# A change to a kernel

A Trainium2 kernel in raw Bass. Each change is traced through the code before it is run; then its result is given, and at the end why.

## The inputs

From the reference program:

~~~python
D_MODEL = 1024
BATCH = 1
SEQ = 128
DEPTH = 4
DEC_BATCH = 1
DEC_SEQ = 128
PAST_LEN = 128
GRID_W = 64
MIXER_KINDS = ('attn', 'mlstm', 'gla')
N_MIXERS = 3
EPS = 1e-6
ATT_HEADS = 16
ATT_KV_HEADS = 4
ATT_GROUP = ATT_HEADS // ATT_KV_HEADS
HEAD_DIM = D_MODEL // ATT_HEADS
WINDOW = 128
Q_BLOCK = 128
ROPE_BASE = 10000.0
MLSTM_HEADS = 8
MLSTM_DK = D_MODEL // MLSTM_HEADS
MLSTM_DV = 2 * D_MODEL // MLSTM_HEADS
MLSTM_CHUNK = 64
CONV_W = 3
GLA_HEADS = 4
GLA_DK = D_MODEL // 2 // GLA_HEADS
GLA_DV = D_MODEL // GLA_HEADS
GLA_GATE_RANK = 16
GLA_TAU = 16.0
GLA_CHUNK = 16
N_EXPERTS = 16
N_GROUPS = 4
EXPERTS_PER_GROUP = N_EXPERTS // N_GROUPS
TOP_K = 2
D_EXPERT = D_MODEL // 2
kernel_name = 'hybrid_dit_attn_mlstm_gla_moe_step'
~~~

The reference program's inputs, by name, type and shape:

~~~text
x_prompt: float32 [1, 128, 1024]
x_sample: float32 [1, 128, 1024]
cache_k_0: float32 [1, 128, 4, 64]
cache_v_0: float32 [1, 128, 4, 64]
state_mlstm_C_1: float32 [1, 2, 8, 256, 128]
state_mlstm_n_1: float32 [1, 2, 8, 128]
state_mlstm_m_1: float32 [1, 2, 8]
state_gla_S_2: float32 [1, 2, 4, 128, 256]
cache_k_3: float32 [1, 128, 4, 64]
cache_v_3: float32 [1, 128, 4, 64]
c: float32 [1, 1024]
c_ctx: float32 [1024]
w_mod: float32 [4, 1024, 6144]
b_mod: float32 [4, 6144]
norm1_g: float32 [4, 1024]
norm2_g: float32 [4, 1024]
final_g: float32 [1024]
router_w: float32 [1024, 16]
router_b: float32 [16]
moe_wg: float32 [4, 16, 1024, 512]
moe_wu: float32 [4, 16, 1024, 512]
moe_wd: float32 [4, 16, 512, 1024]
attn0_w_qkv: float32 [1024, 1536]
attn0_sink: float32 [16]
attn0_w_o: float32 [1024, 1024]
mlstm1_w_in: float32 [1024, 6176]
mlstm1_b_gates: float32 [32]
mlstm1_conv: float32 [3, 2048]
mlstm1_norm_g: float32 [2048]
mlstm1_w_out: float32 [2048, 1024]
gla2_w_in: float32 [1024, 3072]
gla2_w_a1: float32 [2, 1024, 16]
gla2_w_a2: float32 [2, 16, 512]
gla2_b_a: float32 [2, 512]
gla2_norm_g: float32 [1024]
gla2_w_out: float32 [1024, 1024]
attn3_w_qkv: float32 [1024, 1536]
attn3_sink: float32 [16]
attn3_w_o: float32 [1024, 1024]
~~~

## The kernel

This version passes the check below. Parts that the changes do not touch are left out, as marked.

~~~python
from contextlib import ExitStack
import numpy as np
import concourse.bass as bass
from concourse import mybir
F32 = mybir.dt.float32
I32 = mybir.dt.int32
BF16 = mybir.dt.bfloat16
ALU = mybir.AluOpType
ACT = mybir.ActivationFunctionType
AX = mybir.AxisListType
P = 128
D = 1024
T = 128
N2 = 2 * T
# ... lines 15 to 17 left out
HEADS, KV, HD = 16, 4, 64
# ... lines 19 to 21 left out
FE = 512
# ... lines 23 to 28 left out
def constants():
# ... lines 30 to 40 left out
    half, nf = HD // 2, HD // 4
    inv = 10000.0 ** (-np.arange(nf, dtype=np.float32) / np.float32(nf))
    f = i % HD
    pos = np.where(f[:, None] < half, (i // 64)[None, :], (i % 64)[None, :]).astype(np.float32)
# ... lines 45 to 48 left out
    for m in range(P):
        if m % half < nf:
# ... lines 51 to 148 left out
STEP = {name: (sem, i + 1) for sem, names in STEPS.items() for i, name in enumerate(names)}
def program(nc, I, O):
    with ExitStack() as ctx:
# ... lines 152 to 154 left out
        def S(name):
            name = STEP[name][0] if name in STEP else name
            if name not in sems:
                sems[name] = ctx.enter_context(nc.semaphore(name))
            return sems[name]
        PS = ctx.enter_context(nc.psum_tensor("PS", [P, 8, 512], F32))
# ... lines 161 to 203 left out
        def bank(b, lo=0, hi=512):
            return PS[:, b, lo:hi]
# ... lines 206 to 213 left out
        BANKS = ((4, 5), (6, 7))
# ... lines 215 to 219 left out
        SG = ar(4096, FE)
        HID = ar(4608, FE)
        HTS = ar(5120, FE // P, P)
# ... lines 223 to 289 left out
        def serial(eng):
            count = {}
            def run(ins, sem):
                sem = STEP[sem][0] if sem in STEP else sem
                ins.then_inc(S(sem), 1)
                count[sem] = count.get(sem, 0) + 1
                eng.wait_ge(S(sem), count[sem])
            return run
        def wait(eng, sem, v):
            if not isinstance(v, int) or v > 0:
                eng.wait_ge(S(sem), v)
# ... lines 301 to 314 left out
        def used(n):
            kind, l, c = CHUNKS[n]
            a = l // 3
            return {"mod": lambda: ("mod_rows", 12 * l + c + 1),
# ... lines 319 to 328 left out
                    "wd": lambda: ("down", 2 * (NPAIR * l + c % NPAIR) + 2)}[kind]()
# ... lines 330 to 359 left out
        def _(sp):
# ... lines 361 to 404 left out
            sp.wait_ge(S("down"), 2 * NPAIR * DEPTH)
# ... lines 406 to 448 left out
        def _(act):
            run = serial(act)
            A = nc.scalar.activation
            def load(dst, src, sem):
                act.dma_start(dst, src).then_inc(S(sem), 16)
# ... lines 454 to 544 left out
            def mlstm():
# ... lines 546 to 620 left out
                def root(half):
                    run(A(mRT[:, :, 4 * half:4 * half + 4], mSS[:, :, 4 * half:4 * half + 4], ACT.Sqrt, bias=c_("eps"), scale=1.0 / MDV), "l_root")
                def scaled(half):
                    act.wait_ge(S("l_rn"), half + 1)
                    for h in range(4 * half, 4 * half + 4):
# ... lines 626 to 662 left out
            def gla():
# ... lines 664 to 708 left out
                def root(half):
                    run(A(gRT[:, :, 2 * half:2 * half + 2], gSS[:, :, 2 * half:2 * half + 2], ACT.Sqrt, bias=c_("eps"), scale=1.0 / GDV), f"g_root{half}")
                def scaled(half):
                    after(act, f"g_rn{half}")
                    for s in range(2):
                        run(A(gZ[:, s, 2 * half], bank(2 * half, GDV * s, GDV * s + GDV), ACT.Copy, scale=gRN[:, s, 2 * half:2 * half + 1]), "g_za")
# ... lines 715 to 724 left out
            def moe(l):
# ... lines 726 to 734 left out
                def evac(dst, src, func, sem, value):
                    A(dst, src, func).then_inc(S(sem), 1)
                    act.wait_ge(S(sem), value)
# ... lines 738 to 740 left out
                def pair(n, par, more=True, first=False):
                    here = BANKS[par]
# ... lines 743 to 745 left out
                    evac(SG, bank(here[0]), ACT.Silu, "silu", n + 1)
                    if more:
                        wts(n + 1, 1 - par, here[1])
                    for j in range(2):
                        act.wait_ge(S("down"), 2 * n + j + 1)
                        evac(YS[:, 512 * j:512 * j + 512], bank(here[j]), ACT.Copy, "ys", 2 * n + j + 1)
# ... lines 752 to 763 left out
                with act.If(nx > 0):
                    with act.Fori(0, nx) as i:
                        act.wait_ge(S("x_t"), x_step(before, i, "x_up"))
                        evac(SG[:, 0:256], bank(6, 0, 256), ACT.Silu, "x_a", x_step(before, i, "x_silu"))
# ... lines 768 to 787 left out
        def _(pe):
            mm, tp = pe.matmul, pe.transpose
            def group(out, pairs, sem=None, first=True, final=True):
# ... lines 791 to 793 left out
                if sem:
                    ins.then_inc(S(sem), 1)
# ... lines 796 to 842 left out
            def attention(a, l):
# ... lines 844 to 854 left out
                def query(m, half):
                    w = landed(pe, POS["qkv", l, m // 4])
                    if half == 0 and m >= 2:
                        pe.wait_ge(S("a_rope"), 8 * a + m - 1)
                    for k in range(4 * half, 4 * half + 4):
                        ins = mm(bank(5 + m % 2, 0, N2), w[:, k, P * (m % 4):P * (m % 4) + P], H[:, k], start=(k == 0), stop=(k == KD - 1))
                    if half:
# ... lines 862 to 950 left out
            def out_proj(sem, base, n0, src, r, begun=0):
                for c in range(2):
                    w = landed(pe, n0 + c)
                    for m in range(4 * c, 4 * c + 4):
# ... lines 955 to 957 left out
                        group(bank(m % 4, 0, N2), list(zip(tile(w, m % 4), [src[:, k] for k in range(KD)]))[k0:], sem, first=(k0 == 0))
            def mlstm():
# ... lines 960 to 990 left out
                def columns():
                    rows = [mRM[0:40, 0, 0:T], mRM[0:40, 0, T:N2], mEM[0:40, 0:T], mEM[0:40, T:N2], mSC[0:40, T:N2], mROW[0:40, 2, 0:T]]
                    after(pe, "l_rowexp")
                    for i, row in enumerate(rows):
                        tp(bank(6, 40 * i, 40 * i + 40), row, ident[0:40, 0:40])
# ... lines 996 to 1071 left out
                def turn_z(half):
                    for u in range(4):
                        if half:
                            pe.wait_ge(S("l_hn"), 2 * u + 2)
                        h = 4 * half + u
# ... lines 1077 to 1123 left out
            def gla():
# ... lines 1125 to 1211 left out
                def turn_back(half):
                    pe.wait_ge(S("g_za"), 2 * half + 2)
                    pe.wait_ge(S("g_zv"), 2 * half + 2)
                    for h in (2 * half, 2 * half + 1):
# ... lines 1216 to 1219 left out
                turn_scores(0)
                turn_scores(1)
                s0 = landed(pe, POS["s0", 2, 0])
                pe.wait_ge(S("g_qxm"), 2)
                pe.wait_ge(S("g_s_sb"), 2)
                output(0)
                output(1)
                mod_cols(3)
                output(2)
                output(3)
                turn_back(0)
                state(2, 0)
                state(3, 1)
                pe.wait_ge(S("mod"), mod_done(3))
                turn_back(1)
                w = landed(pe, POS["gout", 2, 0])
                for r in range(2):
                    pe.wait_ge(S("g_on"), 4 * r + 4)
                    for m in ((2, 3, 0, 1), (0, 1, 2, 3))[r]:
                        if r == 0 and m == 0:
                            pe.wait_ge(S("g_s_sb"), 4)
                        ins = group(bank(m, 0, N2), [(w[:, k, P * m:P * m + P], gOG[:, k]) for k in range(4 * r, 4 * r + 4)], None, first=(r == 0), final=(r == 1))
                        if r:
                            ins.then_inc(S("g_y"), 1)
                w = landed(pe, POS["gout", 2, 1])
                for m in range(4):
                    pe.wait_ge(S("x"), KD * 5 + m + 1)
                    group(bank(m, 0, N2), zip(tile(w, m), [gOG[:, k] for k in range(KD)]), "g_y")
            def moe(l):
                n0 = POS["wg", l, 0]
                n = 2 * l + 1
                if l == 0:
                    pe.wait_ge(S("load_g"), 16 * 8)
                for k in range(KD):
                    h_ready(n, k)
                    for s in range(2):
                        ins = mm(bank(4 + s, 0, NE), H[:, k, T * s:T * s + T], RW[:, k], start=(k == 0), stop=(k == KD - 1))
                ins.then_inc(S("logit"), 1)
                for s in range(2):
                    for c in range(2):
                        for k in range(4 * c, 4 * c + 4):
                            ins = tp(bank(2 * s + c, P * (k % 4), P * (k % 4) + P), H[:, k, T * s:T * s + T], ident)
                        ins.then_inc(S("ht"), 1)
                warm(WARM[2])
                pe.wait_ge(S("routed"), l + 1)
                M = RT[:, 384:416].rearrange("p (s e) -> p s e", s=2)
                mm(bank(5, 0, NE), c_("lt"), M[:, 0], start=True, stop=True)
                mm(bank(5, NE, 2 * NE), c_("lt"), M[:, 1], start=True, stop=False)
                mm(bank(5, NE, 2 * NE), ones, M[:, 0], start=False, stop=True)
                mm(PS[0:1, 5, 32:48], ones[:, 0:1], M[:, 0], start=True, stop=False)
                mm(PS[0:1, 5, 32:48], ones[:, 0:1], M[:, 1], start=False, stop=True).then_inc(S("rank"), 1)
                pe.wait_ge(S("ht_sb"), 4 * (l + 1))
                def pick(out, rows, onehot, first, final):
                    return mm(out, rows, onehot, start=first, stop=final, skip_group_check=True)
                def gather(banks, sem):
                    for k in range(KD):
                        for s in range(2):
                            ins = pick(bank(banks[k // 4], P * (k % 4), P * (k % 4) + P), HT[:, s, P * k:P * k + P],
                                       PB[:, s].rearrange("p e t -> p (e t)"), s == 0, s == 1)
                        if k in (3, 7):
                            ins.then_inc(S(sem), 1)
                def turn_x(banks, par, sem):
                    for k in range(KD):
                        ins = tp(bank(banks[k // 4], P * (k % 4), P * (k % 4) + P), HT[:, par, P * k:P * k + P], ident)
                        if k in (3, 7):
                            ins.then_inc(S(sem), 1)
                def slot_id():
                    pe.wait_ge(S("onehot"), 2 * (l + 1))
                    for p in range(1, NPAIR):
                        for s in range(2):
                            ins = mm(bank(3, p, p + 1), OH[:, s, p].rearrange("t y n -> t (y n)"), TID[:, s:s + 1], start=(s == 0), stop=(s == 1))
                    ins.then_inc(S("slot_id"), 1)
                def turn_w(b, sem):
                    for s in range(2):
                        ins = tp(bank(b, T * s, T * s + T), WB[:, s].rearrange("p e t -> p (e t)"), ident)
                    ins.then_inc(S(sem), 1)
                def up(ws, b, sem, ready=None):
                    for k in range(KD):
                        if ready is not None and k == KD // 2:
                            pe.wait_ge(S("xg"), ready)
# ... lines 1300 to 1309 stand in the diff
                            ins = mm(PS[64 * e:64 * e + 64, b, :], HTS[:, f, 64 * e:64 * e + 64], w[:, f, 512 * j:512 * j + 512], start=(f == 0), stop=(f == 3))
                    return ins
                def scatter(par, sem=None, first=False, ts=range(8)):
                    for t in ts:
                        ins = pick(bank(t // 2, N2 * (t % 2), N2 * (t % 2) + N2), YS[:, P * t:P * t + P], WTS[:, par, 0:N2],
                                   first and t % 2 == 0, True)
                        if sem and t % 2:
                            ins.then_inc(S(sem), 1)
                def pair(n, par, i, first=False, more=True):
                    here, there = BANKS[par], BANKS[1 - par]
                    pe.wait_ge(S("xg"), 2 * n + 1)
                    def turned_rows():
                        pe.wait_ge(S(f"slot_rows{1 - par}"), 8 * i + (48 * l + 8 if par else 64 * l + 16))
                        turn_x(there, 1 - par, "gather")
                    for g in range(2):
                        ws = [landed(pe, n0 + 6 * i + 2 * g + e) for e in range(2)]
                        up(ws, here[g], "up", 2 * n + 2 if g == 0 else None)
                        if first and g == 0:
                            slot_id()
                        if not first and g == 0:
                            if i == 1:
                                pe.wait_ge(S("idx"), l + 1)
                            pe.wait_ge(S("ys"), 2 * n)
# ... lines 1333 to 1348 stand in the diff
                    if first:
                        turned_rows()
                    down(ws, 1, here[1], (2, 3)).then_inc(S("down"), 1)
                q0 = NPAIR * l
                warm(WARM[3])
                pe.wait_ge(S("pw"), 36 * l + 4)
                gather(BANKS[1], "gather")
                pe.wait_ge(S("pw"), 36 * l + 8)
                turn_w(2, "turn_w")
                pair(q0, 0, 0, first=True)
                for i in range(1, NPAIR):
                    pair(q0 + i, i % 2, i, more=(i + 1 < NPAIR))
                pe.wait_ge(S("ys"), 2 * (q0 + 8))
                scatter(1, "scatter")
                pe.wait_ge(S("table"), l + 1)
                nx = pe.value_load(EXI[0:1, 16:17], min_val=0, max_val=8)
                before = pe.value_load(EXI[0:1, 17:18], min_val=1, max_val=64)
                with pe.If(nx > 0):
                    with pe.Fori(0, nx) as i:
                        pe.wait_ge(S("back"), 32 * (l + 1))
                        pe.wait_ge(S("x_v"), x_step(before, i, "x_pw"))
                        for k in range(KD):
                            for s in range(2):
                                ins = pick(bank(4, 64 * k, 64 * k + 64), HT[:, s, P * k:P * k + P], PB[:, s, 0], s == 0, s == 1)
                        ins.then_inc(S("x_t"), 1)
                        turn_w(5, "x_t")
                        pe.wait_ge(S("x_v"), x_step(before, i, "x_xg"))
                        for j, w in enumerate(("wg", "wu")):
                            pe.wait_ge(S(f"x_landed{j}"), 16 * before + 16 * i)
                            w = slot_view(w, SLOT[n0 + 39 + j])
                            for k in range(KD):
                                for y in range(2):
                                    ins = mm(PS[64 * y:64 * y + 64, 6 + j, 0:256], XG[:, k, 64 * y:64 * y + 64], w[:, k, 256 * y:256 * y + 256], start=(k == 0), stop=(k == KD - 1))
                            ins.then_inc(S("x_t"), 1)
                        pe.wait_ge(S("x_v"), x_step(before, i, "x_hid"))
                        for f in range(2):
                            ins = tp(bank(4, P * f, P * f + P), HID[:, P * f:P * f + P], ident)
                        ins.then_inc(S("x_t"), 1)
                        pe.wait_ge(S("x_v"), x_step(before, i, "x_hts"))
                        pe.wait_ge(S("x_landed2"), 16 * before + 16 * i)
                        wd = slot_view("wd", SLOT[n0 + 41])
                        for f in range(4):
                            for c in range(2):
                                ins = mm(PS[64 * c:64 * c + 64, 5, :], HTS[:, f % 2, 64 * (f // 2):64 * (f // 2) + 64], wd[:, f, 512 * c:512 * c + 512], start=(f == 0), stop=(f == 3))
                        ins.then_inc(S("x_down"), 1)
                        pe.wait_ge(S("scatter"), 4 * (l + 1))
                        pe.wait_ge(S("x_a"), x_step(before, i, "x_ys"))
                        for t in range(4):
                            for c in range(2):
                                ins = pick(bank(2 * c + t // 2, N2 * (t % 2), N2 * (t % 2) + N2), YS[64 * c:64 * c + 64, P * t:P * t + P], WTS[64 * c:64 * c + 64, 0, 0:N2], False, True)
                        ins.then_inc(S("x_scatter"), 1)
            pe.wait_ge(S("x"), 8)
            for c in range(4):
                if c == 2:
                    sumsq(0)
                mod_rows(0, c)
            mod_cols(0)
            for l in range(DEPTH):
                if l:
                    sumsq(2 * l)
                    warm(WARM[0])
                (lambda: attention(l // 3, l), mlstm, gla)[l % 3]()
                sumsq(2 * l + 1)
                warm(WARM[1])
                pe.wait_ge(S("x"), KD * (2 * l + 2))
                moe(l)
            for k in range(KD):
                pe.wait_ge(S("x"), KD * 2 * DEPTH + k + 1)
                for s in range(2):
                    ins = tp(bank(4 + 2 * s + k // 4, P * (k % 4), P * (k % 4) + P), X[:, k, T * s:T * s + T], ident)
                    if k % 4 == 3:
                        ins.then_inc(S("yT"), 1)
        @block.vector
        def _(v):
            run = serial(v)
            tt, ts, stt = v.tensor_tensor, v.tensor_scalar, v.scalar_tensor_tensor
            run(v.memset(PT, 0.0), "zero_rows")
            v.nop().then_inc(S("x_v"), 9)
            after(v, "prmT")
            run(v.tensor_copy(PRM[:, :], bank(4, 0, NPR)), "prm")
# ... lines 1429 to 1461 left out
            def residual(sem, base, l, vec, src, each=1):
                for m in range(KD):
                    v.wait_ge(S(sem), base + m // each + 1)
# ... lines 1465 to 1520 left out
            def mlstm():
# ... lines 1522 to 1604 left out
                def scale(half):
                    v.wait_ge(S("l_root"), half + 1)
                    run(v.reciprocal(mRN[:, :, 4 * half:4 * half + 4], mRT[:, :, 4 * half:4 * half + 4]), "l_rn")
                    for h in range(4 * half, 4 * half + 4):
                        run(ts(mZ[1][:, h], mZ[1][:, h], mRN[:, 1, h:h + 1], None, ALU.mult), "l_zs1")
                def gated(half):
                    for m in range(8 * half, 8 * half + 8):
# ... lines 1612 to 1634 left out
            def gla():
# ... lines 1636 to 1700 left out
                mods(3)
                def scaled(half):
                    h = 2 * half + 1
                    after(v, f"g_root{half}")
                    run(v.reciprocal(gRN[:, :, 2 * half:2 * half + 2], gRT[:, :, 2 * half:2 * half + 2]), f"g_rn{half}")
                    for s in range(2):
                        run(ts(gZ[:, s, h], bank(h, GDV * s, GDV * s + GDV), gRN[:, s, h:h + 1], None, ALU.mult), "g_zv")
                def gated(half):
                    for m in range(4 * half, 4 * half + 4):
                        v.wait_ge(S("g_zt"), m // 2 + 1)
                        run(stt(gOG[:, m], bank(4 + m // 2, N2 * (m % 2), N2 * (m % 2) + N2), prm("gg", 1, m), gR[:, m], ALU.mult, ALU.mult), "g_on")
                after(v, "g_gate")
                scaled(0)
                scaled(1)
                gated(0)
                gated(1)
                residual("g_y", 0, 2, 2, lambda m: bank(m % 4, 0, N2))
            def moe(l):
                def two(at, n=NE):
                    return RT[:, at:at + 2 * n].rearrange("p (s e) -> p s e", s=2)
                def flat(at, n):
                    return RT[:, at:at + n]
                def go(ins, sem="dve"):
                    run(ins, sem)
                sc, sel, M, cmb, rk = two(256), two(288), two(384), two(416), two(448)
                v.wait_ge(S("score"), l + 1)
                go(tt(sel, sc, mid(RB[:, :], 2), ALU.add))
                def beaten(at, src):
                    c = RT[:, at:at + 32 * src.shape[1]].rearrange("p (g i j) -> p g i j", g=src.shape[1], i=4)
                    rows, other = last(src, 4), src.unsqueeze(2).broadcast_to([P, src.shape[1], 4, 4])
                    first = c_("first").rearrange("p (i j) -> p i j", i=4).unsqueeze(1).broadcast_to([P, src.shape[1], 4, 4])
                    go(tt(c[:, :, :, 4:8], other, rows, ALU.is_equal))
                    go(tt(c[:, :, :, 0:4], other, rows, ALU.is_gt))
                    go(tt(c[:, :, :, 4:8], c[:, :, :, 4:8], first, ALU.mult))
                    return c
                g4 = RT[:, 288:320].rearrange("p (g e) -> p g e", e=EPG)
                n4, m4, v4 = [RT[:, at:at + 32].rearrange("p (g e) -> p g e", e=EPG) for at in (512, 544, 576)]
                go(v.tensor_reduce(n4, beaten(928, g4), AX.X, ALU.add))
                go(stt(v4, n4, 1.5, g4, ALU.is_lt, ALU.mult))
                go(ts(m4, n4, 1.5, None, ALU.is_lt))
                gs, ng = flat(608, 8).rearrange("p (s g) -> p s g", s=2), flat(616, 8).rearrange("p (s g) -> p s g", s=2)
                go(v.tensor_reduce(flat(608, 8), v4, AX.X, ALU.add))
                go(v.tensor_reduce(ng, beaten(1184, gs), AX.X, ALU.add))
                go(stt(RT[:, 384:416].rearrange("p (g e) -> p g e", e=EPG), last(flat(616, 8), EPG), 0.5, m4, ALU.is_lt, ALU.mult), "routed")
                go(tt(cmb, M, sc, ALU.mult))
                ws = flat(800, 2)
                go(v.tensor_reduce(ws, cmb, AX.X, ALU.add))
                go(v.reciprocal(ws, ws))
                go(tt(cmb, cmb, last(ws, NE), ALU.mult))
                v.wait_ge(S("rank"), l + 1)
                go(stt(rk, bank(5, 0, 2 * NE).rearrange("p (s e) -> p s e", s=2), 1.0, M, ALU.add, ALU.mult))
                cnt = RT[0:1, 804:820]
                go(v.tensor_copy(cnt, PS[0:1, 5, 32:48]))
                S1 = c_("slot1")
                def slots(e, s, y, lo, weighted):
                    r, c = [t[:, s, e:e + 1] if isinstance(e, int) else t[:, s, bass.ds(e, 1)] for t in (rk, cmb)]
                    if weighted:
                        return ts(WB[:, s, y], lo, r, c, ALU.is_equal, ALU.mult)
                    return ts(PB[:, s, y], lo, r, None, ALU.is_equal)
                def weights(p, n):
                    wait(v, "turn_w", n)
                    for j in range(4):
                        slots(p + NPAIR * (j // 2), j % 2, j // 2, S1[:, 0:SLOTS], True).then_inc(S("pw"), 1)
                    v.wait_ge(S("pw"), 4 * n + (4 * l + 8))
                def onehot(s):
                    e = rk[:, s].rearrange("t (y p) -> t p y", y=2)[:, 1:NPAIR]
                    at = S1[:, 0:SLOTS].unsqueeze(1).unsqueeze(1).broadcast_to([P, NPAIR - 1, 2, SLOTS])
                    go(tt(OH[:, s, 1:NPAIR], at, last(e, SLOTS), ALU.is_equal), "onehot")
                def copy(dst, src, sem, value):
                    v.tensor_copy(dst, src).then_inc(S(sem), 1)
                    v.wait_ge(S(sem), value)
                def by_k(hid):
                    return hid.rearrange("s (k q) -> s q k", k=FE // P)
                def row(x):
                    return x.rearrange("s (q k) -> s q k", k=FE // P)
                def xg(n, banks):
                    for j in range(2):
                        v.wait_ge(S("gather"), 2 * n + j + 1)
                        copy(XG[:, 4 * j:4 * j + 4], bank(banks[j]).rearrange("p (k t) -> p k t", k=4), "xg", 2 * n + j + 1)
                def pair(n, par, more=True):
# ... lines 1781 to 1790 stand in the diff
                for j in range(4):
                    slots(NPAIR * (j // 2), j % 2, j // 2, S1[:, 0:SLOTS], False).then_inc(S("pw"), 1)
                v.wait_ge(S("pw"), 36 * l + 4)
                weights(0, n0)
                xg(n0, BANKS[1])
                weights(1, n0 + 1)
                onehot(0)
                onehot(1)
                fl, cu = RT[0:1, 832:880], RT[0:1, 880:928]
                for b in range(3):
                    go(ts(RT[0:1, 832 + 16 * b:848 + 16 * b], cnt, 64.0 * (b + 1), None, ALU.is_gt), "dve")
                go(v.tensor_tensor_scan(cu, ones[0:1, 0:48], fl, 0.0, ALU.mult, ALU.add), "dve")
                go(tt(fl, fl, cu, ALU.mult), "dve")
                eq = RT[0:1, 1024:1408].rearrange("p (j i) -> p j i", j=8)
                ec = RT[0:1, 1408:1792].rearrange("p (j i) -> p j i", j=8)
                go(tt(eq, mid(fl, 8), last(c_("j1")[0:1], 48), ALU.is_equal), "dve")
                fx = RT[0:1, 1792:1816]
                for j, code in enumerate(("code_e", "code_b")):
                    go(tt(ec, eq, mid(c_(code)[0:1], 8), ALU.mult), "dve")
                    go(v.tensor_reduce(fx[:, 8 * j:8 * j + 8], ec, AX.X, ALU.add), "dve")
                go(v.tensor_copy(fx[:, 16:17], cu[:, 47:48]), "dve")
                cum = sm(632, 8)[0:1, 0:1]
                if l == 0:
                    go(v.memset(cum, 0.0), "dve")
                go(ts(fx[:, 17:18], cum, 1.0, None, ALU.add), "dve")
                go(tt(cum, cum, cu[:, 47:48], ALU.add), "dve")
                go(v.tensor_copy(EXI[0:1, 0:18], fx[:, 0:18]), "table")
                v.wait_ge(S("slot_id"), l + 1)
                idf = RT[:, 480:480 + NPAIR - 1]
                go(ts(idf, bank(3, 1, NPAIR), -1.0, 2.0 * P, ALU.mult, ALU.add))
                go(v.tensor_copy(IDX[:, 1:NPAIR], idf), "idx")
                pair(n0, 0)
                weights(2, n0 + 2)
                pair(n0 + 1, 1)
                weights(3, n0 + 3)
                with v.Fori(1, NPAIR // 2 - 1) as i:
                    pair(2 * i + n0, 0)
                    weights(2 * i + 2, 2 * i + (n0 + 2))
                    pair(2 * i + (n0 + 1), 1)
                    weights(2 * i + 3, 2 * i + (n0 + 3))
                pair(n0 + 6, 0)
                pair(n0 + 7, 1, False)
                nx = v.value_load(EXI[0:1, 16:17], min_val=0, max_val=8)
                before = v.value_load(EXI[0:1, 17:18], min_val=1, max_val=64)
                with v.If(nx > 0):
                    with v.Fori(0, nx) as i:
                        e = v.value_load(EXI[0:1, bass.ds(i, 1)], min_val=0, max_val=NE - 1)
                        lo = v.value_load(EXI[0:1, bass.ds(i + 8, 1)], min_val=64, max_val=192)
                        v.wait_ge(S("x_scatter"), before + i)
                        at = S1[:, bass.ds(lo, SLOTS)]
                        for j in range(4):
                            if j < 2:
                                ins = slots(e, j, 0, at, False)
                            else:
                                r, c = [t[:, j - 2, bass.ds(e, 1)] for t in (rk, cmb)]
                                ins = ts(WB[:, j - 2], mid(at, 2), r, c, ALU.is_equal, ALU.mult)
                            ins.then_inc(S("x_v"), 1)
                            v.wait_ge(S("x_v"), x_step(before, i, "x_p") + (j + 1))
                        v.wait_ge(S("x_t"), x_step(before, i, "x_gather"))
                        for j, (sem, count) in enumerate((("x_v", x_step(before, i, "x_wts")), ("x_v", x_step(before, i, "x_half")))):
                            copy(XG[:, 4 * j:4 * j + 4].rearrange("p k (y t) -> p k y t", y=2), bank(4, 256 * j, 256 * j + 256).rearrange("p (k t) -> p k t", k=4).unsqueeze(2).broadcast_to([P, 4, 2, 64]), sem, count)
                        v.wait_ge(S("x_t"), x_step(before, i, "x_turn_w"))
                        copy(WTS[:, 0, 0:N2], bank(5, 0, N2), "x_v", x_step(before, i, "x_xg"))
                        v.wait_ge(S("x_t"), x_step(before, i, "x_up2"))
                        v.wait_ge(S("x_a"), x_step(before, i, "x_silu"))
                        tt(HID[:, 0:256], SG[:, 0:256], bank(7, 0, 256), ALU.mult).then_inc(S("x_v"), 1)
                        v.wait_ge(S("x_v"), x_step(before, i, "x_hid"))
                        v.wait_ge(S("x_t"), x_step(before, i, "x_turn_h"))
                        copy(HTS[:, 0:2], bank(4, 0, 256).rearrange("p (f t) -> p f t", f=2), "x_v", x_step(before, i, "x_hts"))
                v.wait_ge(S("x_scatter"), before + nx)
                residual("scatter", 4 * l, l, 5, lambda m: bank(m // 2, N2 * (m % 2), N2 * (m % 2) + N2), each=2)
            for l in range(DEPTH):
                norm(2 * l, l, 0)
                wait(v, "back", 32 * l)
                (lambda: attention(l // 3, l), mlstm, gla)[l % 3]()
                norm(2 * l + 1, l, 3)
                moe(l)
            after(v, "y_sq3")
            run(tt(YSS[:, :, 0], YSS[:, :, 0], YSS[:, :, 1], ALU.add), "y_sum")
            after(v, "y_root")
# ... lines 1871 to 1890 left out
    I = {k[3:]: nc.dram_tensor(k, a.shape, F32, kind="ExternalInput").ap() for k, a in arrays.items()}
# ... lines 1892 to 1895 left out
~~~

## The check

Each version is built for the chip and then run in the instruction-level simulator with its race detector on. The run must end, and the outputs must be finite and agree with the reference within bounds. A version can fail by a data race, a semaphore race, a deadlock, NaN or inf, wrong values, a read of memory that it has not written, or a refusal by the build. The simulator fills memory that was never written with NaN and refuses most reads of bytes that still belong to an earlier tile.

## Change 1, to the kernel above

~~~diff
--- before.py
+++ after.py
@@ -1300,10 +1300,13 @@
                         for e, w in enumerate(ws):
                             ins = mm(PS[64 * e:64 * e + 64, b, :], XG[:, k, 64 * e:64 * e + 64], w[:, k], start=(k == 0), stop=(k == KD - 1))
                     ins.then_inc(S(sem), 1)
-                def turn_h(b, sem):
+                def turn_h(n, b, sem):
                     for f in range(4):
+                        if f % 2 == 0:
+                            pe.wait_ge(S("hid"), 2 * n + f // 2 + 1)
                         ins = tp(bank(b, P * f, P * f + P), HID[:, P * f:P * f + P], ident)
-                    ins.then_inc(S(sem), 1)
+                        if f % 2:
+                            ins.then_inc(S(sem), 1)
                 def down(ws, j, b, fs=range(4)):
                     for f in fs:
                         for e, w in enumerate(ws):
@@ -1333,16 +1336,17 @@
                             scatter(1 - par, first=(i == 1), ts=range(6))
                     if more and not first:
                         turned_rows()
-                    pe.wait_ge(S("hid"), n + 1)
-                    turn_h(here[0], "turn_h")
+                    turn_h(n, here[0], "turn_h")
                     if not first:
                         scatter(1 - par, first=(i == 1), ts=range(6, 8))
                     if more:
                         pe.wait_ge(S("pw"), 4 * n + (4 * l + 12))
                         turn_w(here[1], "turn_w")
-                    pe.wait_ge(S("hts"), n + 1)
+                    pe.wait_ge(S("hts"), 2 * n + 1)
                     ws = [landed(pe, n0 + 6 * i + 4 + e) for e in range(2)]
-                    down(ws, 0, here[0]).then_inc(S("down"), 1)
+                    down(ws, 0, here[0], (0, 1))
+                    pe.wait_ge(S("hts"), 2 * n + 2)
+                    down(ws, 0, here[0], (2, 3)).then_inc(S("down"), 1)
                     if more:
                         pe.wait_ge(S("wts"), n + 2)
                     down(ws, 1, here[1], (0, 1))
@@ -1781,10 +1785,12 @@
                     here, there = BANKS[par], BANKS[1 - par]
                     v.wait_ge(S("up"), 2 * n + 2)
                     v.wait_ge(S("silu"), n + 1)
-                    tt(by_k(HID), row(SG), row(bank(here[1])), ALU.mult).then_inc(S("hid"), 1)
-                    v.wait_ge(S("hid"), n + 1)
-                    v.wait_ge(S("turn_h"), n + 1)
-                    copy(HTS, bank(here[0]).rearrange("p (f t) -> p f t", f=4), "hts", n + 1)
+                    for j in range(2):
+                        half = [t[:, :, 2 * j:2 * j + 2] for t in (by_k(HID), row(SG), row(bank(here[1])))]
+                        tt(*half, ALU.mult).then_inc(S("hid"), 1)
+                    for j in range(2):
+                        v.wait_ge(S("turn_h"), 2 * n + j + 1)
+                        copy(HTS[:, 2 * j:2 * j + 2], bank(here[0], N2 * j, N2 * j + N2).rearrange("p (f t) -> p f t", f=2), "hts", 2 * n + j + 1)
                     if more:
                         xg(n + 1, there)
                 n0 = NPAIR * l
~~~

### Trace

1. The diff, hunk by hunk.
 - `turn_h(n, b, sem)`: waits on `hid` before f=0 and f=2, and increments `turn_h` after f=1 and f=3. It still writes `bank(b, P * f, P * f + P)`, all in one bank.
 - PE `pair`: the single `hid` wait goes. The `hts` wait becomes `2 * n + 1`, `down(ws, 0, here[0])` is split into (0, 1) and (2, 3), and an `hts` wait for `2 * n + 2` sits between them.
 - DVE `pair`: the product into `HID` becomes two `tt` by j, with two `hid` increments and no own-engine `hid` wait. The copy into `HTS` becomes two copies of 256 columns from `bank(here[0], ...)`.

2. Is `turn_h` legal, and are its counts right? Per pair `hid` rises by 2, `turn_h` by 2 and `hts` by 2. For n=0, PE waits hid 1 then 2, DVE waits turn_h 1 then 2, and PE waits hts 1 then 2. For n=4, the waits are 9, 10 on all three. For the last pair of layer 0, n=7 (`pair(n0 + 7, 1, False)`), they are 15, 16. Layer 1 goes on from n0=`NPAIR * l`=8: 17, 18. Inside the `Fori`, n is `2 * i + n0`, and `2 * n + j + 1` stays a linear expression of it. Each of the three semaphores has one incrementing engine in the printed lines. Whether omitted lines name `hid`, `hts` or `turn_h` cannot be seen. The printed counts agree.

3. Do the slices match? `by_k(HID)` is "s (k q) -> s q k" with k = 4, so [128, 128, 4], and `[:, :, 2 * j:2 * j + 2]` covers HID columns 256j to 256j+255. `row(SG)` and `row(bank(here[1]))` are "s (q k) -> s q k", giving the matching [128, 128, 2]. The PE reads `HID[:, P * f:P * f + P]`, so f=0,1 need j=0 and f=2,3 need j=1. That matches the `f // 2 + 1` in the wait. One PSUM input and one SBUF input on VectorE is legal, and the output is SBUF.

4. Can the missing own-engine wait after `tt` hurt? The two `tt` write disjoint columns of `HID` and read operands no later `tt` writes. The next instruction on DVE is the copy, which waits on `turn_h`, itself reached only after `hid`. The next pair's `tt` into `HID` comes after `up` of that pair, which the PE issues after this pair's transposes; matmuls complete in program order. `HID` is safe.

5. Can `turn_w(here[1])` overwrite gate products that DVE still reads? The `turn_h` body has waited for hid `2 * n + 2` before it ends, so both `tt` reads of `bank(here[1])` are complete. This closes at `pe.wait_ge(S("hid"), 2 * n + f // 2 + 1)` with f=2.

6. Does the first `HTS` copy run while the PE still writes the bank? With par=0, here[0]=4. On PE: f=0 and f=1 write columns 0 to 255 of bank 4, `turn_h` goes to 1, then hid 2 is awaited, then f=2 and f=3 write columns 256 to 511 of bank 4. On DVE: `tt` j=0, `tt` j=1, then `turn_h` 1, then a read of bank 4 columns 0 to 255 on all partitions. The copy waits for `turn_h` 1 only, and the f=2 transpose waits for hid 2 only; hid 2 is raised by the `tt` just before the copy on DVE. Both are therefore released at about the same moment, with no semaphore between them. The Trainium skill's PSUM page says a TensorE write and a VectorE read of one bank and quadrant at once raise PSUM_COLLISION, disjoint columns included, and that guarding goes by bank × quadrant. This is an unordered bank conflict.

7. Does the early `down` destroy data still to be copied? The PE goes on after f=3: tail `scatter`, `turn_w`, then `pe.wait_ge(S("hts"), 2 * n + 1)`, then `down(ws, 0, here[0], (0, 1))`. That matmul writes `PS[64 * e:64 * e + 64, b, :]`, all 512 columns, with `start=(f == 0)` overwriting. Take n=0, bank 4: hts 1 is raised by the copy of columns 0 to 255. The copy of columns 256 to 511 waits `turn_h` 2 and only then raises hts 2. The PE awaits hts 2 after `down` f=0,1 has been issued. So between hts 1 and hts 2, `down` f=0 overwrites columns 256 to 511 of bank 4 while the second copy may not have read them.

8. Could another wait on the way to `down` order this? `pw` for `4 * n + (4 * l + 12)`: for n=0, l=0 it is 12. `weights(1, n0 + 1)` ends at `4 * 1 + 8` = 12, and DVE runs it before `pair(n0, 0)`. So that wait is already met and says nothing about the copy. `landed` concerns weight loads. `scatter(..., range(6, 8))` waits for nothing in the printed body. `wts` comes after both halves of `down` j=0. For the middle trip n=4 the target is 28, raised by `weights(5, ...)`, which precedes `pair(n0 + 4, 0)` on DVE. For n=7 `more` is False, and even that wait is absent. Nothing orders the second copy before `down` f=0.

9. The second part of `down` does wait for hts `2 * n + 2`, and `HTS[:, 2:4]` is read only by f=2,3 behind it. So the `HTS` reads are covered; the uncovered access is to the PSUM bank that serves as both transposed rows and `down` output. `down` j=1 writes here[1], and its `wts` guard stands unchanged.

10. Deadlock: PE's f=0 needs only the first `tt`, whose inputs need `up` and `silu`; DVE's copies need only `turn_h`. No cycle appears. New `HID` and `HTS` reads each have a writer before them.

11. Weighing. Step 7 gives two accesses to the same PSUM bytes, a DVE read and a PE overwrite, unordered in every pair; step 6 gives a same-bank conflict earlier in each pair. Either is a matter for the race detector at the first pair of the first layer. Wrong values in `HTS` would be a consequence, possible on some timings only and met later. The forecast is a data race on bank `here[0]`.

Verdict before the run: it fails with a data race (chance of passing: 4 in 100).

### Result

The version failed with a data race.

~~~text
PsumBankConflict: PSUM bank conflict (core 0): DVE READ(PS) and the earlier PE WRITE(PS) both use PSUM bank 4, partitions 0-31, and nothing orders them: the earlier instruction is PE instruction #610 and engine DVE is only synchronized with PE instructions through #608.
Prior Instruction I-4123 :  PE Matmult out=[dt.float32@PS_set+2432:[[4096, 128], [1, 128]]] in=[dt.float32@consts_set:[[1595, 128], [1, 128]], dt.float32@arena_set+4992:[[17800, 128], [1, 128]]] start_tensor_calc=True stop_tensor_calc=True is_transpose=True tile_size=(128, 128) tile_position=(0, 0)  update:S[turn_h]++1
Current Instruction I-10241 : DVE TensorCopy wait:S[turn_h]>=1 out=[dt.float32@arena_set+5120:[[17800, 128], [1, 256]]] in=[dt.float32@PS_set+2048:[[4096, 128], [1, 256]]]  update:S[hts]++1
  Fi
~~~

## Trying a fix

Step 6 found it: DVE's TensorCopy (I-10241), waiting `turn_h` >= 1, meets PE's f=3 transpose (#610, I-4123) in bank 4. Copies need both transpose counts; step 7's `down` needs both `hts` counts before overwriting that bank. The message's tail is cut.

~~~diff
--- before.py
+++ after.py
@@ -1343,9 +1343,7 @@
                         pe.wait_ge(S("pw"), 4 * n + (4 * l + 12))
                         turn_w(here[1], "turn_w")
-                    pe.wait_ge(S("hts"), 2 * n + 1)
+                    pe.wait_ge(S("hts"), 2 * n + 2)
                     ws = [landed(pe, n0 + 6 * i + 4 + e) for e in range(2)]
-                    down(ws, 0, here[0], (0, 1))
-                    pe.wait_ge(S("hts"), 2 * n + 2)
-                    down(ws, 0, here[0], (2, 3)).then_inc(S("down"), 1)
+                    down(ws, 0, here[0]).then_inc(S("down"), 1)
                     if more:
                         pe.wait_ge(S("wts"), n + 2)
@@ -1790,5 +1788,5 @@
                         tt(*half, ALU.mult).then_inc(S("hid"), 1)
                     for j in range(2):
-                        v.wait_ge(S("turn_h"), 2 * n + j + 1)
+                        v.wait_ge(S("turn_h"), 2 * n + 2)
                         copy(HTS[:, 2 * j:2 * j + 2], bank(here[0], N2 * j, N2 * j + N2).rearrange("p (f t) -> p f t", f=2), "hts", 2 * n + j + 1)
                     if more:
~~~

All four transposes now end before either copy reads `here[0]`, and both copies end before `down` overwrites it. The split products still release the first two transposes early. No count changes and no cycle appears, since the transposes need only `hid`. The remaining risk is the two `hid` increments with no wait between them, or a left-out line that uses these semaphores; PE already passed both `hid` waits in the failed run, so this weighs little. Chance of passing: 88 in 100.

The patched version passed the check.

The pass shows that it is enough for both copies to follow all four transposes and for `down` to follow both copies; the patched version was not run on a chip. The patch cures the bank conflict and the overwrite named in step 7, though the `hts` hunk was never tested alone. It gives up the early first copy and the early `down` of f=0,1. The `turn_h` increment after f=1 now releases nothing by itself.

## Why change 1 failed

The rule that decides the case is that a TensorE write and a VectorE read are kept apart by PSUM bank and quadrant, disjoint columns included. It comes from the message and agrees with the Trainium skill's PSUM page. Before the change, one `turn_h` increment after f=3, one whole-bank copy and one `hts` count before `down` kept the transposes, the copy and `down` in `here[0]` in order.

A chip would be harmed too where the accesses overlap: that page reports `PSUM_COLLISION` and wrong reads. No chip run is shown.

The trace in hindsight. Step 6 decided it, and it holds: it names the reported pair of accesses. Step 7's second fault follows from the printed lines, but no message reports it. The patched version lacks it, because `down` waits for both `hts` counts.

The pass settles, for the checker, steps 3 and 5: the split products remain in the patched version with the same slices. It also bears out step 4, since the two `tt` still run with no `hid` wait on DVE. Step 2 left open whether omitted lines use these semaphores; the verdict did not rest on that.

To carry over. When a semaphore is split so that a VectorE copy may start after half of the TensorE transposes, check whether the other half still writes the same PSUM bank and quadrant, and whether a later matmul writes there before the last copy has ended. Disjoint columns within one bank and quadrant do not separate the engines.
